# Three-branch token mixer: differential attention, mLSTM, indexed sparse attention, gated projections

A Trainium2 kernel in raw Bass, and a series of changes to it. Each change is traced through the code, then its result is given.

The kernel normalises `x`, then streams weights through a ring of four `raw` slots: the sync engine loads units, ScalarE rounds each into `whi`, VectorE subtracts to get `wlo`, and TensorE multiplies into the `stream` PSUM banks. The parts `PS`, `PA`, `PB`, `PC`, `PP` and `PO` number these units in one sequence, and the mixer work of the three branches runs on the same engines between the units. Ordering between engines is by explicit semaphores: `raw_landed`, `whi_ready`, `wlo_ready` and `units_done` drive the ring. `Steps` counts chained instructions of one engine, on VectorE in `dve_step`, and waits for each one before the next. Buffers such as `scratch`, `area0` and `area1` are shared by views whose lives follow each other.

## The inputs

The reference program's inputs, by name, type and shape:

~~~text
x: float32 [1, 256, 2048]
pre_norm_g: float32 [1, 2048]
w_in: float32 [1, 2048, 18776]
da_lambda: float32 [1, 4, 64]
da_norm_g: float32 [1, 128]
ml_conv_w: float32 [1, 4, 1024]
ml_conv_b: float32 [1, 1024]
ml_gate_b: float32 [1, 2, 4]
ml_norm_g: float32 [1, 256]
dsa_kv_norm_g: float32 [1, 256]
dsa_ik_norm_g: float32 [1, 64]
dsa_w_uv: float32 [1, 8, 256, 128]
w_branch: float32 [1, 3, 1024, 2048]
w_out: float32 [1, 2048, 2048]
post_norm_g: float32 [1, 2048]
~~~

## The kernel

This version passes the check below. Parts that the changes do not touch are left out, as marked.

~~~python
import math
from contextlib import ExitStack
import concourse.bass as bass
from concourse import mybir
F32 = mybir.dt.float32
F32R = mybir.dt.float32r
ALU = mybir.AluOpType
ACT = mybir.ActivationFunctionType
AX = mybir.AxisListType
P = 128
D_MODEL = 2048
SEQ = 256
TILES = SEQ // P
KT = D_MODEL // P
WIDTH = 1024
YT = WIDTH // P
BRANCHES = 3
EPS = 1e-6
LAM_INIT = 0.8 - 0.6 * math.exp(0.0)
DA_HEADS, DA_DIM, DA_V = 8, 64, 128
ML_HEADS, ML_QK, ML_V, ML_CONV = 4, 128, 256, 4
DSA_HEADS, DSA_LATENT, DSA_V = 8, 256, 128
IDX_HEADS, IDX_DIM, TOPK = 16, 64, SEQ // 4
COL_A = 0
COL_ML_QKV = 4096
COL_ML_IF = 6144
COL_ML_OZ = 6152
COL_DSA_Q = 8200
COL_DSA_KV = 10248
COL_IQ = 10504
COL_IK = 11528
COL_DSA_Z = 11608
COL_GATES = 12632
KV0, IK0, IW0, IF0, SMALL = 0, 256, 320, 336, 344
GROUP = 512
UNIT_KT = 2
RING = 4
AHEAD = 4
FULL_UNITS = KT // UNIT_KT
HALF_UNITS = YT // UNIT_KT
MASKED = -1e38
TAKEN = -3e38
class Part:
    def __init__(self, unit0, group0, turns, units, groups):
        self.unit0, self.group0, self.turns, self.units, self.groups = unit0, group0, turns, units, groups
    def unit(self, i, k):
        return i * self.units + (self.unit0 + k)
    def group(self, i, k):
        return i * self.groups + (self.group0 + k)
    def next(self, turns, units, groups):
        return Part(self.unit0 + self.turns * self.units, self.group0 + self.turns * self.groups,
                    turns, units, groups)
PS = Part(0, 0, 1, FULL_UNITS, 1)
PA = PS.next(4, 2 * FULL_UNITS, 2)
PB = PA.next(4, 2 * FULL_UNITS, 2)
PC = PB.next(4, 2 * FULL_UNITS, 2)
PAIR_UNITS = FULL_UNITS + HALF_UNITS
PP = [PC.next(4, PAIR_UNITS, 2)]
PP.append(PP[0].next(4, PAIR_UNITS, 2))
PP.append(PP[1].next(4, PAIR_UNITS, 2))
PO = PP[2].next(1, 4 * FULL_UNITS, 4)
ALL_UNITS = PO.unit0 + PO.units
def landed_count(part, i, k):
    use = (part.unit0 + k) // RING
    if part is PS and use < 2:
        return 48 * (use + 1)
    return i * (16 * part.units // RING) + (16 * (use - 2) + 96 + 16)
def split_span(part, k):
    n = k + AHEAD
    return SMALL if part is PS and n < FULL_UNITS else GROUP
class Steps:
    def __init__(self, engine, sem):
        self.engine, self.sem, self.base, self.k, self.per, self.i = engine, sem, 0, 0, 0, 0
    def enter(self, i, per):
        self.base, self.i, self.per, self.k = self.base + self.k, i, per, 0
    def leave(self, turns):
        assert self.k == self.per, (self.k, self.per)
        self.base, self.k, self.per, self.i = self.base + turns * self.per, 0, 0, 0
    def step(self, instruction):
        self.k += 1
        instruction.then_inc(self.sem, 1)
        self.engine.wait_ge(self.sem, self.i * self.per + (self.base + self.k))
def build(nc, x, pre_norm_g, w_in, da_lambda, da_norm_g, ml_conv_w, ml_conv_b, ml_gate_b, ml_norm_g,
          dsa_kv_norm_g, dsa_ik_norm_g, dsa_w_uv, w_branch, w_out, post_norm_g, out):
    with ExitStack() as ctx:
        def sb(name, shape, dt=F32):
            return ctx.enter_context(nc.sbuf_tensor(name, shape, dt))
        def sem(name):
            return ctx.enter_context(nc.semaphore(name))
        xhi = sb("xhi", [P, KT, SEQ], F32R)
# ... lines 91 to 117 left out
        da_negmax_c = tiny[:, 16:20]
        da_sum_c = tiny[:, 20:24]
        da_rsum_c = tiny[:, 24:28]
        acol_h, guard_h = tiny[:, 28:30], tiny[:, 30:32]
        den, rden = tiny[:, 32:34], tiny[:, 34:36]
        dsa_negmax_c, dsa_sum_c, dsa_rsum_c = tiny[:, 36:38], tiny[:, 38:40], tiny[:, 40:42]
        da_ss = tiny[:, 44:60].rearrange("p (h t) -> p h t", t=TILES)
        ml_ss = tiny[:, 60:68].rearrange("p (h t) -> p h t", t=TILES)
        sso, rstdo = tiny[:, 68:76].rearrange("p (t g) -> p t g", t=TILES), tiny[:, 76:78]
        acol = tiny[:, 80:88].rearrange("p (t h) -> p t h", t=TILES)
        guard = tiny[:, 88:96].rearrange("p (t h) -> p t h", t=TILES)
        iw_pair = tiny[:, 96:100].rearrange("p (t e) -> p t e", t=TILES)
        top8 = tiny[:, 100:116].rearrange("p (t e) -> p t e", t=TILES)
        gate_in = tiny[:, 116:132].rearrange("p (t e) -> p t e", t=TILES)
        conv_h = tiny[:, 132:142].rearrange("p (a j) -> p a j", a=2)
        one = tiny[:, 142:143]
        spare = [tiny[:, 143 + n:144 + n] for n in range(10)]
        def view(base, at, *shape):
            n = 1
            for s in shape:
                n *= s
            flat = base[:, at:at + n]
            if len(shape) == 2:
                return flat.rearrange("p (a b) -> p a b", a=shape[0])
            if len(shape) == 3:
                return flat.rearrange("p (a b c) -> p a b c", a=shape[0], b=shape[1])
            return flat
        early = mixed[:, :, :].rearrange("p t n -> p (t n)")
        x_sb = mixed
        turned = area0[:, :, :].rearrange("p t n -> p (t n)")[:, 0:KT * SEQ].rearrange("p (k s) -> p k s", k=KT)
        da_q, da_k, da_v = (view(early, 256 * n, TILES, P) for n in range(3))
        da_qkT = view(early, 768, 2, SEQ)
# ... lines 150 to 165 left out
        ikT = view(scratch, 1024, SEQ)
        ml_v = view(scratch, 1280, TILES, ML_V + 1)
        ml_eo = view(scratch, 1794, TILES, ML_V)
        ml_ez = view(scratch, 2306, TILES, ML_V)
        ml_negM = view(scratch, 2818, ML_HEADS, SEQ)
        row_a, row_b, row_c, row_negM = (scratch[0:ML_HEADS, 1794 + SEQ * n:1794 + SEQ * (n + 1)] for n in range(4))
        row_one = scratch[0:ML_HEADS, 1280:1280 + SEQ]
        ik2 = view(scratch, 2818, TILES, 2 * IDX_DIM)
        ya_blk = sb("ya_blk", [P, TILES, 256])
        w_uv = area1[:, 0, 0:2048].rearrange("p (h c v) -> p h c v", h=DSA_HEADS, c=2)
        sig = view(area1[:, 1, :], 0, TILES, GROUP)
        prod = view(area1[:, 1, :], 1024, TILES, GROUP)
        room0, room1 = area1[:, 0, 2048:3072], area1[:, 1, 2048:3072]
        iq_sb = view(room0, 0, TILES, P)
        iqT = view(room0, 256, SEQ)
        idx_acc = view(scratch, 2560, 3 * P)
        select = view(scratch, 1280, 3 * P)
        idx_relu = view(room1, 0, 2, 3 * P)
        dsa_q = view(room0, 0, TILES, DSA_LATENT)
        dsa_qT = view(room0, 512, 2, SEQ)
        dsa_obT = view(room1, 0, 2, SEQ)
        dsa_pT = view(room1, 512, 3 * P)
        dsa_s = view(scratch, 1664, 3 * P)
        dsa_sig = view(scratch, 2048, TILES, P)
        out_sb = area0[:, :, 0:D_MODEL]
        x_again = area0[:, :, D_MODEL:2 * D_MODEL]
        post_g = area1[:, 0, D_MODEL:2 * D_MODEL]
        stream = [[ctx.enter_context(nc.psum_tensor(f"stream{g}{t}", [P, GROUP], F32)) for t in range(TILES)]
                  for g in range(2)]
        M = [ctx.enter_context(nc.psum_tensor(f"mixer{n}", [P, GROUP], F32)) for n in range(4)]
        banks = [stream[0][0], stream[0][1], stream[1][0], stream[1][1], *M]
# ... lines 197 to 242 left out
        ROW_OUT = D_MODEL // GROUP
# ... lines 244 to 250 left out
        def _(sp):
            def load_group(units, part, i, k0, source, col, ahead=False, waited=False):
                for u in range(units):
                    k = k0 + u
                    slot = (part.unit0 + k) % RING
                    if not (waited and u == 0):
                        sp.wait_ge(wlo_ready, part.unit(i, k) - RING + 1 + (ahead and u == units - 1))
                    sp.dma_start(raw[:, slot, :, :],
                                 source[:, UNIT_KT * u:UNIT_KT * (u + 1), bass.ds(col, GROUP)]
                                 ).then_inc(raw_landed[slot], 16)
            def load_small(u):
                slot = u % RING
                if u >= RING:
                    sp.wait_ge(wlo_ready, u - RING + 1)
                for at, col, n in ((KV0, COL_DSA_KV, DSA_LATENT), (IK0, COL_IK, IDX_DIM + IDX_HEADS),
                                   (IF0, COL_ML_IF, 2 * ML_HEADS)):
                    sp.dma_start(raw[:, slot, :, at:at + n],
                                 w_in_d[:, UNIT_KT * u:UNIT_KT * (u + 1), col:col + n]
                                 ).then_inc(raw_landed[slot], 16)
            for t in range(TILES):
                sp.dma_start(x_sb[:, t, :], x_d[:, t, :]).then_inc(x_landed, 16)
            sp.dma_start(rows[0:32, :], ml_conv_w[0].rearrange("j (b d) -> (j b) d", d=P)).then_inc(consts_landed, 16)
            sp.dma_start(rows[32:40, :], ml_conv_b[0].rearrange("(b d) -> b d", d=P)).then_inc(consts_landed, 16)
            sp.dma_start(rows[40:56, :], pre_norm_g[0].rearrange("(b d) -> b d", d=P)).then_inc(consts_landed, 16)
            for u in range(RING):
                load_small(u)
            for to, of in ((lam_in[:, :, :].rearrange("p a b -> p (a b)"), da_lambda[0].rearrange("a b -> (a b)")),
                           (da_g[:, :], da_norm_g[0]), (ml_g[:, :], ml_norm_g[0]), (kv_g[:, :], dsa_kv_norm_g[0]),
                           (ik_g[:, :], dsa_ik_norm_g[0]), (gate_b[:, :], ml_gate_b[0].rearrange("a b -> (a b)"))):
                sp.dma_start(to, of.partition_broadcast(P)).then_inc(consts_landed, 16)
            for u in range(RING, FULL_UNITS):
                load_small(u)
# ... lines 283 to 285 left out
            for turn0, col in ((0, COL_ML_QKV), (2, COL_ML_OZ)):
                with sp.Fori(0, 2) as i:
                    for g in range(2):
                        load_group(FULL_UNITS, PB, i, (2 * turn0 + g) * FULL_UNITS, w_in_d,
                                   i * 2 * GROUP + (col + g * GROUP))
            with sp.Fori(0, 2) as i:
                for g in range(2):
                    load_group(FULL_UNITS, PC, i, g * FULL_UNITS, w_in_d, i * 2 * GROUP + (COL_DSA_Q + g * GROUP))
            for turn, col in ((2, COL_IQ), (3, COL_DSA_Z)):
                for g in range(2):
                    load_group(FULL_UNITS, PC, 0, (2 * turn + g) * FULL_UNITS, w_in_d, col + g * GROUP)
            for b in range(BRANCHES):
                if b == 1:
                    sp.wait_ge(yb_ready, ML_HEADS * TILES)
                    sp.dma_start(w_uv, dsa_w_uv[0].rearrange("h (c p) v -> p h c v", p=P)).then_inc(uv_landed, 16)
                with sp.Fori(0, PP[b].turns) as i:
                    load_group(FULL_UNITS, PP[b], i, 0, w_in_d, i * GROUP + (COL_GATES + b * D_MODEL), ahead=True)
                    load_group(HALF_UNITS, PP[b], i, FULL_UNITS, w_branch_d[b], i * GROUP, waited=True)
            sp.wait_ge(y_psum, 8)
            for t in range(TILES):
                sp.dma_start(x_again[:, t, :], x_d[:, t, :]).then_inc(end_landed, 16)
            sp.dma_start(post_g, post_norm_g[0].partition_broadcast(P)).then_inc(end_landed, 16)
            for g in range(ROW_OUT):
                load_group(FULL_UNITS, PO, 0, g * FULL_UNITS, w_out_d, g * GROUP)
            for n in range(TILES * ROW_OUT):
                t, g = n // ROW_OUT, n % ROW_OUT
                sp.wait_ge(y_final, n + 1)
                sp.dma_start(out_d[:, t, g * GROUP:(g + 1) * GROUP],
                             out_sb[:, t, g * GROUP:(g + 1) * GROUP]).then_inc(stored, 16)
            sp.wait_ge(stored, 16 * TILES * ROW_OUT)
        @block.gpsimd
        def _(pool):
            steps = Steps(pool, pool_step)
# ... lines 319 to 330 left out
            nc.gpsimd.affine_select(out=selrow[:, :, :], in_=selrow[:, :, :], compare_op=ALU.not_equal, fill=1.0,
                                    base=0, pattern=[[-1, ML_HEADS], [0, P]], channel_multiplier=1
                                    ).then_inc(masks_ready, 1)
            pool.wait_ge(banks_free, 4 + 2 * PB.group0)
            pool.wait_ge(consts_landed, 9 * 16)
            with pool.Fori(0, PB.turns) as i:
                for s in range(2):
                    h = i * 2 + s
                    pool.wait_ge(units_done, PB.unit(i, s * FULL_UNITS))
                    for n, to in enumerate((da_q, da_k, da_v)):
                        nc.gpsimd.tensor_copy(to, area0[:, :, bass.ds(h * P + n * WIDTH, P)]).then_inc(da_fetched, 1)
                    pool.wait_ge(da_o_out, h + 2)
                    nc.gpsimd.tensor_tensor(da_sq, da_o, da_o, ALU.mult).then_inc(da_pool, 1)
                    nc.gpsimd.tensor_copy(area0[:, :, bass.ds(h * P, P)], da_o).then_inc(da_pool, 1)
            pool.wait_ge(banks_free, 4 + 2 * PC.group0)
            pool.wait_ge(rows_copied, 4)
            pool.wait_ge(ya_ready, TILES * DA_HEADS)
            conv_cols = cols[:, 0:40].rearrange("p (j a h) -> p a h j", a=2, h=ML_HEADS)
            with pool.Fori(0, PC.turns) as i:
# ... lines 350 to 366 left out
                nc.gpsimd.tensor_tensor(diagonals, diagonals, upper[:, :].unsqueeze(1).broadcast_to([P, 2, P]),
                                        ALU.mult).then_inc(ml_E_ready, 1)
                pool.wait_ge(ml_h_ready, i * 2 + 4)
                nc.gpsimd.tensor_tensor(ml_sq, ml_h, ml_h, ALU.mult).then_inc(ml_pool, 1)
                nc.gpsimd.tensor_copy(area1[:, :, bass.ds(i * ML_V + WIDTH, ML_V)], ml_h).then_inc(ml_pool, 1)
            pool.wait_ge(yb_ready, ML_HEADS * TILES)
            nc.gpsimd.memset(mixed[:, :, :], 0.0).then_inc(mixed_zero, 1)
            pool.wait_ge(banks_free, 4 + 2 * PP[0].group0)
            with pool.Fori(0, PP[0].turns) as i:
                for s in range(2):
                    pool.wait_ge(units_done, PP[0].unit(i, 6 * s))
                    pool.wait_ge(idx_added, i * 8 + (4 * s + 1))
                    nc.gpsimd.tensor_copy(iq_sb, area0[:, :, bass.ds(i * 256 + (2048 + P * s), P)]
                                          ).then_inc(idx_fetched, 1)
# ... lines 381 to 395 left out
        def _(act):
            def round_unit(part, i, k):
                n = k + AHEAD
                slot = (part.unit0 + n) % RING
                width = SMALL if part is PS and n < FULL_UNITS else GROUP
                act.wait_ge(raw_landed[slot], landed_count(part, i, n))
                if part.unit0 + n >= RING:
                    act.wait_ge(units_done, part.unit(i, n) - RING + 1)
                nc.scalar.activation(whi[:, slot, :, 0:width], raw[:, slot, :, 0:width], ACT.Copy
                                     ).then_inc(whi_ready, 1)
            def take_group(part, i, k_end, bank_pair, to, width=GROUP):
                act.wait_ge(units_done, part.unit(i, k_end))
                for t in range(TILES):
                    nc.scalar.activation(to[t], stream[bank_pair][t][:, 0:width], ACT.Copy).then_inc(banks_free, 1)
            for t in range(TILES):
                if t == 0:
# ... lines 412 to 483 left out
            with act.Fori(0, PC.turns) as i:
                for v in range(2 * FULL_UNITS):
# ... lines 486 to 495 left out
                    if v == 9:
                        act.wait_ge(ml_gated, i + 1)
                        nc.scalar.activation(ml_eo, area1[:, :, bass.ds(i * ML_V + 2 * WIDTH, ML_V)], ACT.Exp,
                                             scale=-1.0).then_inc(ml_eoz, 1)
# ... lines 500 to 512 left out
            def gates(part, i, n0):
                act.wait_ge(units_done, part.unit(i, FULL_UNITS))
                act.wait_ge(prod_ready, i * 2 + (2 * n0 + 2))
                for t in range(TILES):
                    nc.scalar.activation(sig[:, t, :], stream[part.group0 % 2][t][:, :], ACT.Exp, scale=-1.0
                                         ).then_inc(gate_exp, 1)
            act.wait_ge(yb_ready, ML_HEADS * TILES)
            with act.Fori(0, PP[0].turns) as i:
# ... lines 521 to 534 left out
            def turn_y(n):
                for b in range(4):
                    act.wait_ge(y_psum, 4 * n + b + 1)
                    nc.scalar.activation(yhi[:, 2 * b:2 * b + 2, :], M[b][:, :].rearrange("p (k s) -> p k s", k=2),
                                         ACT.Copy).then_inc(yhi_ready, 1)
            act.wait_ge(units_done, PP[1].unit0)
            turn_y(0)
            with act.Fori(0, PP[1].turns) as i:
                for v in range(PAIR_UNITS):
# ... lines 544 to 550 left out
                    if u == 2:
                        act.wait_ge(dsa_negmax, h * 2 + 2)
                        for t, a, n in ((0, 0, P), (1, P, 2 * P)):
                            nc.scalar.activation(dsa_s[:, a:a + n], dsa_s[:, a:a + n], ACT.Exp,
                                                 bias=dsa_negmax_c[:, t:t + 1], accum_out=dsa_sum_c[:, t:t + 1]
                                                 ).then_inc(dsa_exp, 1)
                        act.wait_ge(dsa_y, h * 2 + 1)
                        nc.scalar.activation(dsa_sig, area0[:, :, bass.ds(h * P + 3 * WIDTH, P)], ACT.Exp,
                                             scale=-1.0).then_inc(dsa_ez, 1)
# ... lines 560 to 587 left out
                                         accum_out=sso[:, t, g:g + 1]).then_inc(out_ss, 1)
                    nc.scalar.activation(out_sb[:, t, g * GROUP:(g + 1) * GROUP], pair[t][:, :], ACT.Copy
                                         ).then_inc(out_copied, 1)
            act.wait_ge(out_ms, 1)
            nc.scalar.activation(rstdo, rstdo, ACT.Sqrt).then_inc(out_std, 1)
        @block.vector
        def _(dve):
            steps = Steps(dve, dve_step)
            def split_unit(part, i, k):
                n = k + AHEAD
                slot = (part.unit0 + n) % RING
                width = SMALL if part is PS and n < FULL_UNITS else GROUP
                dve.wait_ge(whi_ready, part.unit(i, n) + 1)
                nc.vector.tensor_tensor(wlo[:, slot, :, 0:width], raw[:, slot, :, 0:width],
                                        whi[:, slot, :, 0:width].bitcast(F32), ALU.subtract).then_inc(wlo_ready, 1)
            nc.vector.memset(spare[0], 0.0).then_inc(banks_free, 4)
            nc.vector.memset(spare[1], 0.0).then_inc(da_o_out, 1)
            nc.vector.memset(spare[2], 0.0).then_inc(ml_h_ready, 2)
            nc.vector.memset(spare[3], 0.0).then_inc(ml_gated, 1)
            nc.vector.memset(spare[4], 0.0).then_inc(ylo_ready, 1)
            nc.vector.memset(spare[5], 0.0).then_inc(idx_added, 1)
            nc.vector.memset(spare[6], 0.0).then_inc(dsa_y, 1)
            nc.vector.memset(spare[7], 0.0).then_inc(gate_exp, 2)
            nc.vector.memset(spare[8], 0.0).then_inc(prod_ready, 2)
            steps.step(nc.vector.memset(one, 1.0))
            dve.wait_ge(ssx_ready, 2)
            nc.vector.tensor_scalar(rstdx, ssx, 1.0 / D_MODEL, EPS, ALU.mult, ALU.add).then_inc(msx_ready, 1)
            for k in range(-AHEAD, 0):
                split_unit(PS, 0, k)
            dve.wait_ge(stdx_ready, 1)
            steps.step(nc.vector.reciprocal(rstdx, rstdx))
            for t in range(TILES):
                nc.vector.tensor_scalar(x_sb[:, t, :], x_sb[:, t, :], rstdx[:, t:t + 1], None, ALU.mult
                                        ).then_inc(xn_ready, 1)
            dve.wait_ge(cols_ready, 1)
            for k in range(KT):
                if k % 2 == 0:
                    dve.wait_ge(x_turned, k // 2 + 1)
                nc.vector.tensor_scalar(turned[:, k, :], banks[(k // 2 + 1) % 8][:, (k % 2) * SEQ:(k % 2 + 1) * SEQ],
# ... lines 627 to 640 left out
            steps.step(nc.vector.tensor_scalar(neglam, neglam, LAM_INIT, None, ALU.subtract))
            dve.wait_ge(banks_free, 4 + 2 * PA.group0)
            junk = view(scratch, 0, TILES, DSA_LATENT)
            junk2 = view(scratch, 512, TILES, IDX_DIM)
# ... lines 645 to 683 left out
            with dve.Fori(0, PB.turns) as i:
                steps.enter(i, 2 * 10)
                for s in range(2):
                    h = i * 2 + s
                    for u in range(FULL_UNITS):
# ... lines 689 to 697 left out
                        if u == 1:
# ... lines 699 to 703 left out
                            for t, a, n in ((0, 0, P), (1, P, 2 * P)):
                                nc.vector.tensor_reduce(da_negmax_c[:, 2 * t:2 * t + 2], da_s[:, :, a:a + n], AX.X,
                                                        ALU.max, negate=True).then_inc(da_negmax, 1)
                        if u == 3:
                            dve.wait_ge(da_exp, h * 4 + 4)
# ... lines 709 to 717 left out
                        if u == 5:
                            dve.wait_ge(da_av, h + 1)
                            nc.vector.tensor_copy(da_o, M[0][:, 0:SEQ].rearrange("p (t v) -> p t v", t=TILES)
                                                  ).then_inc(da_o_out, 1)
                        if u == 7:
                            dve.wait_ge(da_pool, h * 2 + 2)
                            steps.step(nc.vector.tensor_reduce(da_ss[:, bass.ds(h, 1), :].rearrange("p h t -> p (h t)"),
                                                               da_sq, AX.X, ALU.add))
                steps.leave(PB.turns)
            nc.vector.tensor_scalar(da_ss, da_ss, 1.0 / DA_V, EPS, ALU.mult, ALU.add).then_inc(da_ms, 1)
            dve.wait_ge(da_std, 1)
            steps.step(nc.vector.reciprocal(da_ss, da_ss))
            steps.step(nc.vector.tensor_scalar(da_ss, da_ss, 1.0 - LAM_INIT, None, ALU.mult))
            for h in range(DA_HEADS):
                for t in range(TILES):
                    z = area0[:, t, 3 * WIDTH + h * P:3 * WIDTH + (h + 1) * P]
                    nc.vector.scalar_tensor_tensor(z, area0[:, t, h * P:(h + 1) * P], da_ss[:, h, t:t + 1], z,
                                                   ALU.mult, ALU.mult).then_inc(ya_ready, 1)
            dve.wait_ge(ya_ready, TILES * DA_HEADS)
            nc.vector.memset(ml_xT[:, :, 0:ML_CONV - 1], 0.0)
            steps.step(nc.vector.memset(ml_v[:, :, ML_V:ML_V + 1], 1.0))
            dve.wait_ge(rows_copied, 4)
            with dve.Fori(0, PC.turns) as i:
                steps.enter(i, 16)
                for v in range(2 * FULL_UNITS):
                    split_unit(PC, i, v)
                    if v == 1:
                        dve.wait_ge(ml_xT_ready, i + 1)
                        dve.wait_ge(ml_fetched, i * 6 + 6)
                        for j in range(ML_CONV):
                            for a in range(2):
                                x_j = ml_xT[:, a, j:j + SEQ]
                                if j == 0:
                                    last = nc.vector.tensor_scalar(ml_cT[:, a, :], x_j, conv_h[:, a, 0:1],
                                                                   conv_h[:, a, 4:5], ALU.mult, ALU.add)
                                else:
                                    last = nc.vector.scalar_tensor_tensor(ml_cT[:, a, :], x_j, conv_h[:, a, j:j + 1],
                                                                          ml_cT[:, a, :], ALU.mult, ALU.add)
                            if j < ML_CONV - 1:
                                steps.step(last)
                        last.then_inc(ml_conv, 1)
                    if v == 2:
# ... lines 760 to 765 left out
                        nc.vector.tensor_tensor(ylo[:, bass.ds(i * 2, 2), :],
                                                M[2][:, :].rearrange("p (k s) -> p k s", k=2),
                                                yhi[:, bass.ds(i * 2, 2), :].bitcast(F32), ALU.subtract
                                                ).then_inc(ylo_ready, 1)
                    if v == 4:
                        dve.wait_ge(ml_es, i + 1)
# ... lines 772 to 779 left out
                    if v == 8:
# ... lines 781 to 788 left out
                        for t in range(TILES):
                            nc.vector.tensor_scalar(ml_h[:, t, :], M[2 + t][:, 0:ML_V], rden[:, t:t + 1], None,
                                                    ALU.mult).then_inc(ml_h_ready, 1)
                    if v == 10:
                        dve.wait_ge(ml_eoz, i * 2 + 2)
                        steps.step(nc.vector.tensor_scalar(ml_ez, ml_ez, 1.0, None, ALU.add))
                        steps.step(nc.vector.tensor_scalar(ml_eo, ml_eo, 1.0, None, ALU.add))
                        steps.step(nc.vector.tensor_tensor(ml_ez, ml_eo, ml_ez, ALU.mult))
                        steps.step(nc.vector.reciprocal(ml_ez, ml_ez))
                        z = area1[:, :, bass.ds(i * ML_V + 3 * WIDTH, ML_V)]
                        steps.step(nc.vector.tensor_tensor(ml_ez, z, ml_ez, ALU.mult))
                        nc.vector.tensor_tensor(z, ml_ez, ml_g[:, :].unsqueeze(1).broadcast_to([P, TILES, ML_V]),
                                                ALU.mult).then_inc(ml_gated, 1)
                    if v == 15:
                        dve.wait_ge(ml_pool, i * 2 + 2)
                        steps.step(nc.vector.tensor_reduce(ml_ss[:, bass.ds(i, 1), :].rearrange("p h t -> p (h t)"),
                                                           ml_sq, AX.X, ALU.add))
                steps.leave(PC.turns)
            nc.vector.tensor_scalar(ml_ss, ml_ss, 1.0 / ML_V, EPS, ALU.mult, ALU.add).then_inc(ml_ms, 1)
            dve.wait_ge(ml_std, 1)
            steps.step(nc.vector.reciprocal(ml_ss, ml_ss))
            for h in range(ML_HEADS):
                for t in range(TILES):
                    z = area1[:, t, 3 * WIDTH + h * ML_V:3 * WIDTH + (h + 1) * ML_V]
                    nc.vector.scalar_tensor_tensor(z, area1[:, t, WIDTH + h * ML_V:WIDTH + (h + 1) * ML_V],
                                                   ml_ss[:, h, t:t + 1], z, ALU.mult, ALU.mult).then_inc(yb_ready, 1)
            dve.wait_ge(yb_ready, ML_HEADS * TILES)
            def open_gates(part, i, n0):
                dve.wait_ge(gate_exp, i * 2 + (2 * n0 + 4))
                steps.step(nc.vector.tensor_scalar(sig, sig, 1.0, None, ALU.add))
                steps.step(nc.vector.reciprocal(sig, sig))
            def gate_branch(part, i, n0):
                dve.wait_ge(units_done, part.unit(i, PAIR_UNITS))
                for t in range(TILES):
                    nc.vector.tensor_tensor(prod[:, t, :], stream[(part.group0 + 1) % 2][t][:, :], sig[:, t, :],
                                            ALU.mult).then_inc(prod_ready, 1)
                for t in range(TILES):
                    dve.wait_ge(prod_ready, i * 2 + (2 * n0 + t + 3))
                    to = mixed[:, t, bass.ds(i * GROUP, GROUP)]
                    steps.step(nc.vector.tensor_tensor(to, to, prod[:, t, :], ALU.add))
            dve.wait_ge(mixed_zero, 1)
            nc.vector.tensor_copy(idx_acc, causal[:, :])
            with dve.Fori(0, PP[0].turns) as i:
                steps.enter(i, 4)
                for v in range(PAIR_UNITS):
# ... lines 834 to 836 left out
                    if u == 4:
                        dve.wait_ge(idx_relu_ready, p * 2 + 2)
                        dve.wait_ge(idx_fetched, p * 2 + 2)
                        for e in range(2):
                            dve.wait_ge(idx_added, p * 4 + (2 * e + 1))
                            for t, a, n in ((0, 0, P), (1, P, 2 * P)):
                                nc.vector.scalar_tensor_tensor(idx_acc[:, a:a + n], idx_relu[:, e, a:a + n],
                                                               iw_pair[:, t, e:e + 1], idx_acc[:, a:a + n],
                                                               ALU.mult, ALU.add).then_inc(idx_added, 1)
                    if v == FULL_UNITS:
                        open_gates(PP[0], i, 0)
                gate_branch(PP[0], i, 0)
                steps.leave(PP[0].turns)
            def turn_y(n):
                for b in range(4):
                    dve.wait_ge(yhi_ready, 4 + 4 * n + b + 1)
                    nc.vector.tensor_tensor(ylo[:, 2 * b:2 * b + 2, :], M[b][:, :].rearrange("p (k s) -> p k s", k=2),
                                            yhi[:, 2 * b:2 * b + 2, :].bitcast(F32), ALU.subtract
                                            ).then_inc(ylo_ready, 1)
            turn_y(0)
            dve.wait_ge(idx_added, 1 + 4 * IDX_HEADS // 2)
            steps.step(nc.vector.tensor_copy(select, idx_acc))
            for r in range(TOPK // 8):
# ... lines 860 to 867 left out
            with dve.Fori(0, PP[1].turns) as i:
                steps.enter(i, 2 * 5 + 4)
                for v in range(PAIR_UNITS):
# ... lines 871 to 873 left out
                    if u == 1:
# ... lines 875 to 877 left out
                        for t, a, n in ((0, 0, P), (1, P, 2 * P)):
                            nc.vector.tensor_reduce(dsa_negmax_c[:, t:t + 1], dsa_s[:, a:a + n], AX.X, ALU.max,
                                                    negate=True).then_inc(dsa_negmax, 1)
                    if u == 2:
                        dve.wait_ge(dsa_exp, h * 2 + 2)
# ... lines 883 to 888 left out
                    if u == 5:
                        dve.wait_ge(dsa_out, h + 1)
                        for t in range(TILES):
                            nc.vector.scalar_tensor_tensor(area0[:, t, bass.ds(h * P + 3 * WIDTH, P)],
                                                           M[0][:, t * P:(t + 1) * P], dsa_rsum_c[:, t:t + 1],
                                                           dsa_sig[:, t, :], ALU.mult, ALU.mult).then_inc(dsa_y, 1)
                    if v == FULL_UNITS:
                        open_gates(PP[1], i, 4)
                gate_branch(PP[1], i, 4)
                steps.leave(PP[1].turns)
            turn_y(1)
            with dve.Fori(0, PP[2].turns) as i:
                steps.enter(i, 4)
                for v in range(PAIR_UNITS):
                    split_unit(PP[2], i, v)
                    if v == FULL_UNITS:
                        open_gates(PP[2], i, 8)
                gate_branch(PP[2], i, 8)
                steps.leave(PP[2].turns)
            nc.vector.memset(spare[9], 0.0).then_inc(merged, 1)
            for b in range(8):
                dve.wait_ge(merged_hi, b + 1)
                nc.vector.tensor_tensor(xlo[:, 2 * b:2 * b + 2, :],
                                        banks[4 + b % 4][:, :].rearrange("p (k s) -> p k s", k=2),
                                        xhi[:, 2 * b:2 * b + 2, :].bitcast(F32), ALU.subtract).then_inc(merged_lo, 1)
            for k in range(PO.units - AHEAD):
                split_unit(PO, 0, k)
            dve.wait_ge(out_ss, TILES * ROW_OUT)
            steps.step(nc.vector.tensor_reduce(rstdo, sso, AX.X, ALU.add))
            nc.vector.tensor_scalar(rstdo, rstdo, 1.0 / D_MODEL, EPS, ALU.mult, ALU.add).then_inc(out_ms, 1)
            dve.wait_ge(out_std, 1)
            dve.wait_ge(end_landed, 48)
            dve.wait_ge(out_copied, TILES * ROW_OUT)
            steps.step(nc.vector.reciprocal(rstdo, rstdo))
            for n in range(TILES * ROW_OUT):
# ... lines 924 to 928 left out
        def _(pe):
# ... lines 930 to 943 left out
            def open_banks(part, i, k):
                pe.wait_ge(banks_free, i * (2 * part.groups) + (2 * (part.group0 + k) + 2))
            pe.wait_ge(masks_ready, 1)
            pe.wait_ge(consts_landed, 9 * 16)
# ... lines 948 to 981 left out
            with pe.Fori(0, PB.turns) as i:
                for s in range(2):
                    h = i * 2 + s
                    open_banks(PB, i, s)
                    for u in range(FULL_UNITS):
                        multiply(PB, i, s * FULL_UNITS + u, u, FULL_UNITS, (PB.group0 + s) % 2, xhi, xlo)
                        if u == 0:
                            pe.wait_ge(da_fetched, h * 3 + 3)
                            pe.wait_ge(da_o_out, h + 1)
                            for n, of in enumerate((da_q, da_k)):
                                for t in range(TILES):
# ... lines 993 to 1063 left out
            def gate_units(part, i, v, n0):
                if v == 0:
                    pe.wait_ge(gate_exp, i * 2 + (2 * n0 + 2))
                multiply(part, i, v, v, FULL_UNITS, part.group0 % 2, xhi, xlo)
            def branch_units(part, i, v, n0, ylo_count):
                if v == FULL_UNITS:
                    pe.wait_ge(prod_ready, i * 2 + (2 * n0 + 2))
                    pe.wait_ge(banks_free, 4 + 2 * PP[0].group0)
                    pe.wait_ge(ylo_ready, ylo_count)
                multiply(part, i, v, v - FULL_UNITS, HALF_UNITS, (part.group0 + 1) % 2, yhi, ylo)
            def turn_y(area):
                for b in range(4):
                    for j in range(2):
                        for t in range(TILES):
                            kt = 2 * b + j
                            last = nc.tensor.transpose(M[b][:, j * SEQ + t * P:j * SEQ + (t + 1) * P],
                                                       area[:, t, 3 * WIDTH + kt * P:3 * WIDTH + (kt + 1) * P],
                                                       ident[:, :])
                    last.then_inc(y_psum, 1)
# ... lines 1083 to 1183 left out
_INS = ["x", "pre_norm_g", "w_in", "da_lambda", "da_norm_g", "ml_conv_w", "ml_conv_b", "ml_gate_b", "ml_norm_g",
        "dsa_kv_norm_g", "dsa_ik_norm_g", "dsa_w_uv", "w_branch", "w_out", "post_norm_g"]
def kernel(**inputs):
# ... lines 1187 to 1191 left out
    for name in _INS:
        a = np.ascontiguousarray(inputs[name])
        arrays[f"in_{name}"] = a
        args.append(nc.dram_tensor(f"in_{name}", a.shape, mybir.dt.from_np(a.dtype), kind="ExternalInput").ap())
    out = nc.dram_tensor("out_0", (1, SEQ, D_MODEL), F32, kind="ExternalOutput").ap()
# ... lines 1197 to 1200 left out
~~~

## The check

Each version is built for the chip and then run in the instruction-level simulator with its race detector on. The run must end, and the outputs must be finite and agree with the reference within bounds. A version can fail by a data race (a PSUM bank conflict among them), a semaphore race, a deadlock, NaN or inf, wrong values, a read of memory that it has not written, or a refusal by the build. The simulator fills memory that was never written with NaN and refuses most reads of bytes that still belong to an earlier tile.

## Change 1, to the kernel above

~~~diff
--- before.py
+++ after.py
@@ -72,7 +72,7 @@
     def __init__(self, engine, sem):
         self.engine, self.sem, self.base, self.k, self.per, self.i = engine, sem, 0, 0, 0, 0
     def enter(self, i, per):
-        self.base, self.i, self.per, self.k = self.base + self.k, i, per, 0
+        self.i, self.per, self.k = i, per, 0
     def leave(self, turns):
         assert self.k == self.per, (self.k, self.per)
         self.base, self.k, self.per, self.i = self.base + turns * self.per, 0, 0, 0
@@ -130,8 +130,8 @@
         top8 = tiny[:, 100:116].rearrange("p (t e) -> p t e", t=TILES)
         gate_in = tiny[:, 116:132].rearrange("p (t e) -> p t e", t=TILES)
         conv_h = tiny[:, 132:142].rearrange("p (a j) -> p a j", a=2)
-        one = tiny[:, 142:143]
-        spare = [tiny[:, 143 + n:144 + n] for n in range(10)]
+        spare = tiny[:, 150:151]
+        one = tiny[:, 151:152]
         def view(base, at, *shape):
             n = 1
             for s in shape:
@@ -178,7 +178,7 @@
         room0, room1 = area1[:, 0, 2048:3072], area1[:, 1, 2048:3072]
         iq_sb = view(room0, 0, TILES, P)
         iqT = view(room0, 256, SEQ)
-        idx_acc = view(scratch, 2560, 3 * P)
+        idx_acc = view(room0, 512, 3 * P)
         select = view(scratch, 1280, 3 * P)
         idx_relu = view(room1, 0, 2, 3 * P)
         dsa_q = view(room0, 0, TILES, DSA_LATENT)
@@ -600,15 +600,15 @@
                 dve.wait_ge(whi_ready, part.unit(i, n) + 1)
                 nc.vector.tensor_tensor(wlo[:, slot, :, 0:width], raw[:, slot, :, 0:width],
                                         whi[:, slot, :, 0:width].bitcast(F32), ALU.subtract).then_inc(wlo_ready, 1)
-            nc.vector.memset(spare[0], 0.0).then_inc(banks_free, 4)
-            nc.vector.memset(spare[1], 0.0).then_inc(da_o_out, 1)
-            nc.vector.memset(spare[2], 0.0).then_inc(ml_h_ready, 2)
-            nc.vector.memset(spare[3], 0.0).then_inc(ml_gated, 1)
-            nc.vector.memset(spare[4], 0.0).then_inc(ylo_ready, 1)
-            nc.vector.memset(spare[5], 0.0).then_inc(idx_added, 1)
-            nc.vector.memset(spare[6], 0.0).then_inc(dsa_y, 1)
-            nc.vector.memset(spare[7], 0.0).then_inc(gate_exp, 2)
-            nc.vector.memset(spare[8], 0.0).then_inc(prod_ready, 2)
+            nc.vector.memset(spare, 0.0).then_inc(banks_free, 4)
+            nc.vector.memset(spare, 0.0).then_inc(da_o_out, 1)
+            nc.vector.memset(spare, 0.0).then_inc(ml_h_ready, 2)
+            nc.vector.memset(spare, 0.0).then_inc(ml_gated, 1)
+            nc.vector.memset(spare, 0.0).then_inc(ylo_ready, 1)
+            nc.vector.memset(spare, 0.0).then_inc(idx_added, 1)
+            nc.vector.memset(spare, 0.0).then_inc(dsa_y, 1)
+            nc.vector.memset(spare, 0.0).then_inc(gate_exp, 2)
+            nc.vector.memset(spare, 0.0).then_inc(prod_ready, 2)
             steps.step(nc.vector.memset(one, 1.0))
             dve.wait_ge(ssx_ready, 2)
             nc.vector.tensor_scalar(rstdx, ssx, 1.0 / D_MODEL, EPS, ALU.mult, ALU.add).then_inc(msx_ready, 1)
@@ -738,7 +738,7 @@
             steps.step(nc.vector.memset(ml_v[:, :, ML_V:ML_V + 1], 1.0))
             dve.wait_ge(rows_copied, 4)
             with dve.Fori(0, PC.turns) as i:
-                steps.enter(i, 16)
+                steps.enter(i, 17)
                 for v in range(2 * FULL_UNITS):
                     split_unit(PC, i, v)
                     if v == 1:
@@ -803,6 +803,7 @@
                         dve.wait_ge(ml_pool, i * 2 + 2)
                         steps.step(nc.vector.tensor_reduce(ml_ss[:, bass.ds(i, 1), :].rearrange("p h t -> p (h t)"),
                                                            ml_sq, AX.X, ALU.add))
+                        steps.step(nc.vector.memset(spare, 0.0))
                 steps.leave(PC.turns)
             nc.vector.tensor_scalar(ml_ss, ml_ss, 1.0 / ML_V, EPS, ALU.mult, ALU.add).then_inc(ml_ms, 1)
             dve.wait_ge(ml_std, 1)
@@ -905,7 +906,7 @@
                         open_gates(PP[2], i, 8)
                 gate_branch(PP[2], i, 8)
                 steps.leave(PP[2].turns)
-            nc.vector.memset(spare[9], 0.0).then_inc(merged, 1)
+            nc.vector.memset(spare, 0.0).then_inc(merged, 1)
             for b in range(8):
                 dve.wait_ge(merged_hi, b + 1)
                 nc.vector.tensor_tensor(xlo[:, 2 * b:2 * b + 2, :],
~~~

The change stops `Steps.enter` adding `self.k` to `self.base`, gives all semaphore-priming memsets one `spare` column, moves `one`, adds a stepped memset per PC turn, and places `idx_acc` in `room0`. Two things are to be checked: whether `idx_acc` shares no `room0` columns with data live at the same time, and whether every `Steps.step` wait equals the number of increments its semaphore has been given.

`idx_acc = view(room0, 512, 3 * P)` covers columns 512 to 895 of `room0`, and `dsa_qT = view(room0, 512, 2, SEQ)` covers 512 to 1023, so 384 columns are shared. The read `steps.step(nc.vector.tensor_copy(select, idx_acc))` is followed by a wait on `dve_step` whose target comes from `Steps`. `enter` now sets `k` to 0 without adding it to `base`, so the steps of `one`, `rstdx` and `neglam`, at least three increments, are missing from later targets. That wait can be met early, so the step counts are faulty from the first loop that calls `enter` on; whether anything orders the writes of `dsa_qT` after this read lies in lines left out.

The vector block opens earlier, with nine memsets of one column. `nc.vector.memset(spare, 0.0).then_inc(banks_free, 4)` writes column 150 of `tiny`, and `nc.vector.memset(spare, 0.0).then_inc(da_o_out, 1)` writes column 150 again. No wait stands between them; the block's first wait follows `memset(one, 1.0)`. The second write is unordered against the first, a data race. All nine store 0.0, so a chip would hold 0.0 there in any order.

Verdict: it fails with a data race.

Result: the version failed with a data race.

~~~text
RaceCondition: Single-core race (core 0)
WRITE(tiny) without proper synchronization with prior op WRITE(tiny) which is DVE instruction #1, but this WRITE is only synchronized with DVE instructions through #0.
Prior Instruction I-2418 : DVE Memset out=[dt.float32@tiny_set+150:[[160, 128], [1, 1]]] mode=Const constant=0  update:S[banks_free]+=4
Current Instruction I-2419 : DVE Memset out=[dt.float32@tiny_set+150:[[160, 128], [1, 1]]] mode=Const constant=0  update:S[da_o_out]++1
~~~

## Change 2, to the kernel above

~~~diff
--- before.py
+++ after.py
@@ -299,8 +299,8 @@
                     sp.wait_ge(yb_ready, ML_HEADS * TILES)
                     sp.dma_start(w_uv, dsa_w_uv[0].rearrange("h (c p) v -> p h c v", p=P)).then_inc(uv_landed, 16)
                 with sp.Fori(0, PP[b].turns) as i:
-                    load_group(FULL_UNITS, PP[b], i, 0, w_in_d, i * GROUP + (COL_GATES + b * D_MODEL), ahead=True)
-                    load_group(HALF_UNITS, PP[b], i, FULL_UNITS, w_branch_d[b], i * GROUP, waited=True)
+                    load_group(FULL_UNITS, PP[b], i, 0, w_in_d, i * GROUP + (COL_GATES + b * D_MODEL))
+                    load_group(HALF_UNITS, PP[b], i, FULL_UNITS, w_branch_d[b], i * GROUP)
             sp.wait_ge(y_psum, 8)
             for t in range(TILES):
                 sp.dma_start(x_again[:, t, :], x_d[:, t, :]).then_inc(end_landed, 16)
~~~

The change drops `ahead=True` and `waited=True` from the gate and branch loads, so every unit waits on `wlo_ready` for its own slot alone. Two things are to be checked: whether each load into `raw` waits until the unit that last held its slot has been split, and whether `raw_landed` counts only one use of a slot at a time, as `landed_count` assumes.

Unit N uses slot `N % RING`, last held by unit N - 4. `split_unit` reads `raw` after `dve.wait_ge(whi_ready, part.unit(i, n) + 1)`, so ScalarE has read that unit before its split raises `wlo_ready`. `PP[0].unit0` is 8 + 3 * 64 = 200. In turn 0, `k` = 7 is unit 207 in slot 3 and waits for 204 splits, units 0 to 203; 203 held slot 3. `k` = 8 is unit 208 in slot 0 and waits for 205 splits, which include unit 204. Each load follows both readers of its slot.

`raw_landed[slot]` gains 48 in each of its first two uses and 16 in every later one. For unit 208 `use` is 52, and `landed_count` gives 16 * 50 + 112 = 912, equal to 96 + 51 * 16. ScalarE waits for 896 before rounding unit 204, so nothing of 204 is in flight when 208 is issued. That is the one semaphore per in-flight slot which the Trainium skill, "DMA: Bandwidth & Descriptors", asks for. Each wait needs only splits of lower units, and unit 208's wait for 205 splits stood before the load of unit 207 in the kernel above, so no load waits for more than it did and the ring keeps moving.

Verdict: it passes the check.

Result: the version passed the check.

## Change 3, on top of change 2

~~~diff
--- before.py
+++ after.py
@@ -72,7 +72,7 @@
     def __init__(self, engine, sem):
         self.engine, self.sem, self.base, self.k, self.per, self.i = engine, sem, 0, 0, 0, 0
     def enter(self, i, per):
-        self.base, self.i, self.per, self.k = self.base + self.k, i, per, 0
+        self.i, self.per, self.k = i, per, 0
     def leave(self, turns):
         assert self.k == self.per, (self.k, self.per)
         self.base, self.k, self.per, self.i = self.base + turns * self.per, 0, 0, 0
@@ -130,8 +130,8 @@
         top8 = tiny[:, 100:116].rearrange("p (t e) -> p t e", t=TILES)
         gate_in = tiny[:, 116:132].rearrange("p (t e) -> p t e", t=TILES)
         conv_h = tiny[:, 132:142].rearrange("p (a j) -> p a j", a=2)
-        one = tiny[:, 142:143]
-        spare = [tiny[:, 143 + n:144 + n] for n in range(10)]
+        spare = tiny[:, 150:151]
+        one = tiny[:, 151:152]
         def view(base, at, *shape):
             n = 1
             for s in shape:
@@ -178,7 +178,7 @@
         room0, room1 = area1[:, 0, 2048:3072], area1[:, 1, 2048:3072]
         iq_sb = view(room0, 0, TILES, P)
         iqT = view(room0, 256, SEQ)
-        idx_acc = view(scratch, 2560, 3 * P)
+        idx_acc = view(room0, 512, 3 * P)
         select = view(scratch, 1280, 3 * P)
         idx_relu = view(room1, 0, 2, 3 * P)
         dsa_q = view(room0, 0, TILES, DSA_LATENT)
@@ -298,7 +298,8 @@
                 if b == 1:
                     sp.wait_ge(yb_ready, ML_HEADS * TILES)
                     sp.dma_start(w_uv, dsa_w_uv[0].rearrange("h (c p) v -> p h c v", p=P)).then_inc(uv_landed, 16)
-                with sp.Fori(0, PP[b].turns) as i:
+                with sp.Fori(1, PP[b].turns + 1) as n:
+                    i = n - 1
                     load_group(FULL_UNITS, PP[b], i, 0, w_in_d, i * GROUP + (COL_GATES + b * D_MODEL))
                     load_group(HALF_UNITS, PP[b], i, FULL_UNITS, w_branch_d[b], i * GROUP)
             sp.wait_ge(y_psum, 8)
@@ -600,15 +601,15 @@
                 dve.wait_ge(whi_ready, part.unit(i, n) + 1)
                 nc.vector.tensor_tensor(wlo[:, slot, :, 0:width], raw[:, slot, :, 0:width],
                                         whi[:, slot, :, 0:width].bitcast(F32), ALU.subtract).then_inc(wlo_ready, 1)
-            nc.vector.memset(spare[0], 0.0).then_inc(banks_free, 4)
-            nc.vector.memset(spare[1], 0.0).then_inc(da_o_out, 1)
-            nc.vector.memset(spare[2], 0.0).then_inc(ml_h_ready, 2)
-            nc.vector.memset(spare[3], 0.0).then_inc(ml_gated, 1)
-            nc.vector.memset(spare[4], 0.0).then_inc(ylo_ready, 1)
-            nc.vector.memset(spare[5], 0.0).then_inc(idx_added, 1)
-            nc.vector.memset(spare[6], 0.0).then_inc(dsa_y, 1)
-            nc.vector.memset(spare[7], 0.0).then_inc(gate_exp, 2)
-            nc.vector.memset(spare[8], 0.0).then_inc(prod_ready, 2)
+            nc.vector.memset(spare, 0.0).then_inc(banks_free, 4)
+            nc.vector.memset(spare, 0.0).then_inc(da_o_out, 1)
+            nc.vector.memset(spare, 0.0).then_inc(ml_h_ready, 2)
+            nc.vector.memset(spare, 0.0).then_inc(ml_gated, 1)
+            nc.vector.memset(spare, 0.0).then_inc(ylo_ready, 1)
+            nc.vector.memset(spare, 0.0).then_inc(idx_added, 1)
+            nc.vector.memset(spare, 0.0).then_inc(dsa_y, 1)
+            nc.vector.memset(spare, 0.0).then_inc(gate_exp, 2)
+            nc.vector.memset(spare, 0.0).then_inc(prod_ready, 2)
             steps.step(nc.vector.memset(one, 1.0))
             dve.wait_ge(ssx_ready, 2)
             nc.vector.tensor_scalar(rstdx, ssx, 1.0 / D_MODEL, EPS, ALU.mult, ALU.add).then_inc(msx_ready, 1)
@@ -738,7 +739,7 @@
             steps.step(nc.vector.memset(ml_v[:, :, ML_V:ML_V + 1], 1.0))
             dve.wait_ge(rows_copied, 4)
             with dve.Fori(0, PC.turns) as i:
-                steps.enter(i, 16)
+                steps.enter(i, 17)
                 for v in range(2 * FULL_UNITS):
                     split_unit(PC, i, v)
                     if v == 1:
@@ -803,6 +804,7 @@
                         dve.wait_ge(ml_pool, i * 2 + 2)
                         steps.step(nc.vector.tensor_reduce(ml_ss[:, bass.ds(i, 1), :].rearrange("p h t -> p (h t)"),
                                                            ml_sq, AX.X, ALU.add))
+                        steps.step(nc.vector.memset(spare, 0.0))
                 steps.leave(PC.turns)
             nc.vector.tensor_scalar(ml_ss, ml_ss, 1.0 / ML_V, EPS, ALU.mult, ALU.add).then_inc(ml_ms, 1)
             dve.wait_ge(ml_std, 1)
@@ -905,7 +907,7 @@
                         open_gates(PP[2], i, 8)
                 gate_branch(PP[2], i, 8)
                 steps.leave(PP[2].turns)
-            nc.vector.memset(spare[9], 0.0).then_inc(merged, 1)
+            nc.vector.memset(spare, 0.0).then_inc(merged, 1)
             for b in range(8):
                 dve.wait_ge(merged_hi, b + 1)
                 nc.vector.tensor_tensor(xlo[:, 2 * b:2 * b + 2, :],
~~~

The change runs the sync engine's branch loops from 1 with `i = n - 1`, stops `Steps.enter` updating `self.base`, shares one `spare` column, moves `one` and `idx_acc`, and adds a stepped memset per PC turn. Two things are to be checked: whether `load_group` gets the same waits and columns each turn, and whether each `Steps.step` wait counts all earlier increments of its semaphore.

`with sp.Fori(1, PP[b].turns + 1) as n:` runs `n` from 1 to 4, so `i = n - 1` takes 0 to 3 as in the version it starts from. `part.unit(i, k)` and `i * GROUP` get the same values, so waits and columns are unchanged and this place holds. `enter`, however, drops `self.k`: the steps of `one`, `rstdx` and `neglam` raised `dve_step` by at least three outside loops, and targets inside and after later loops omit them. That is a fault, first felt at a loop's `enter`. The move of `idx_acc` to columns 512 to 895 of `room0`, under `dsa_qT` at 512 to 1023, is touched later still.

The vector block starts with nine memsets of `spare`, now the single column `tiny[:, 150:151]`. The one that raises `banks_free` by 4 is followed at once by the one that raises `da_o_out`. No wait separates the two writes of column 150, so they form a data race before any `Steps` target is used. Every value stored is 0.0, so a chip would not be harmed by this pair.

Verdict: it fails with a data race.

Result: the version failed with a data race.

~~~text
RaceCondition: Single-core race (core 0)
WRITE(tiny) without proper synchronization with prior op WRITE(tiny) which is DVE instruction #1, but this WRITE is only synchronized with DVE instructions through #0.
Prior Instruction I-2433 : DVE Memset out=[dt.float32@tiny_set+150:[[160, 128], [1, 1]]] mode=Const constant=0  update:S[banks_free]+=4
Current Instruction I-2434 : DVE Memset out=[dt.float32@tiny_set+150:[[160, 128], [1, 1]]] mode=Const constant=0  update:S[da_o_out]++1
~~~

## Change 4, to the kernel above

~~~diff
--- before.py
+++ after.py
@@ -72,7 +72,7 @@
     def __init__(self, engine, sem):
         self.engine, self.sem, self.base, self.k, self.per, self.i = engine, sem, 0, 0, 0, 0
     def enter(self, i, per):
-        self.base, self.i, self.per, self.k = self.base + self.k, i, per, 0
+        self.i, self.per, self.k = i, per, 0
     def leave(self, turns):
         assert self.k == self.per, (self.k, self.per)
         self.base, self.k, self.per, self.i = self.base + turns * self.per, 0, 0, 0
@@ -178,7 +178,7 @@
         room0, room1 = area1[:, 0, 2048:3072], area1[:, 1, 2048:3072]
         iq_sb = view(room0, 0, TILES, P)
         iqT = view(room0, 256, SEQ)
-        idx_acc = view(scratch, 2560, 3 * P)
+        idx_acc = view(room0, 512, 3 * P)
         select = view(scratch, 1280, 3 * P)
         idx_relu = view(room1, 0, 2, 3 * P)
         dsa_q = view(room0, 0, TILES, DSA_LATENT)
~~~

The change removes the addition of `self.k` to `self.base` from `Steps.enter` and moves `idx_acc` from `scratch` to `room0`. Two things are to be checked: whether steps taken before a loop are still counted in the values that `Steps.step` waits for in and after it, and whether no other view of `room0` is in use over the columns of `idx_acc` during its life.

`steps.step` is called outside loops for `one`, `rstdx` and `neglam`, so `dve_step` gains at least three increments before `PB`. `enter` then sets `k` to 0 and keeps `base`. Inside `steps.enter(i, 2 * 10)`, step j of turn i waits for `base` + 20 * i + j, while the increments issued stand at least three higher. From the first step of `PB` on, the wait can be met by older steps, and VectorE can go on while the instruction just issued is still writing.

The next instruction of a chain can then read an unfinished result. The Trainium skill, "VectorE: DVE Perf Modes", states that the flush between operations does not make such a read safe. The other steps of the `PB` loop, in lines left out, come first; the same pattern is printed at the loop's end: step 80 reduces into `da_ss`, its wait can be met with 77 `PB` steps finished or fewer, and `nc.vector.tensor_scalar(da_ss, da_ss, ...)` follows.

`idx_acc` at columns 512 to 895 of `room0` also overlaps `dsa_qT` at 512 to 1023, but its first write from `causal` comes after `PC`. The chained reads in `PB` race before that.

Verdict: it fails with a data race.

Result: the version failed with a data race.

~~~text
RaceCondition: Single-core race (core 0)
READ(mixed) without proper synchronization with prior op WRITE(mixed) which is DVE instruction #146, but this READ is only synchronized with DVE instructions through #144.
Prior Instruction I-2644 : DVE TensorScalarPtr wait:S[da_ez]>=R[DVE_tmp_2641] out=[dt.float32@mixed_set+2816:[[4096, 128], [1, 256]]] in=[dt.float32@mixed_set+2816:[[4096, 128], [1, 256]], 1] op0=AluOpType.add reverse0=False op1=AluOpType.bypass reverse1=False apply_transpose=False is_tensor_scalar_addr=False is_scalar_tensor_tensor=False is_tensor_tensor_scan=False negate_second_output=False  update:S[dve_step]++1
Current Instruction I-2650 : DVE Reciprocal wait:S[dve_step]>=R[DVE_tmp_2647] out=[dt.float32@mixed_set+2816:[[4096, 128], [1, 256]]] in=[dt.float32@mixed_set+2816:[[4096, 128], [1, 256]]]  update:S[dve_step]++1
~~~
